# Regrouping the chunk Gram matmuls by head pair across four PSUM banks, with the gate product and first-level transposes moved to other banks

A Trainium2 kernel in raw Bass, reviewed for correctness before it was run.

## The reference

~~~python
import jax, jax.numpy as jnp
from jax import lax
import numpy as np
D_MODEL = 2048
BATCH = 1
SEQ = 256
DEPTH = 1
ATT_HEAD_DIM = 128
ATT_HEADS = D_MODEL // ATT_HEAD_DIM
ATT_KV_HEADS = ATT_HEADS // 4
ATT_GROUP = ATT_HEADS // ATT_KV_HEADS
WINDOW = 128
BLOCK = 128
ROPE_THETA = 10000.0
RWKV_HEAD_DIM = 64
RWKV_HEADS = D_MODEL // RWKV_HEAD_DIM
RWKV_DIM = RWKV_HEADS * RWKV_HEAD_DIM
DECAY_LORA = max(32, int(round(1.8 * D_MODEL ** 0.5 / 32)) * 32)
ICLR_LORA = max(32, int(round(1.8 * D_MODEL ** 0.5 / 32)) * 32)
GATE_LORA = max(32, int(round(0.6 * D_MODEL ** 0.8 / 32)) * 32)
D_FF = 4 * D_MODEL
NORM_EPS = 1e-6
GN_EPS = 64e-5
MASK_VALUE = -1e30
Q_COLS = ATT_HEADS * ATT_HEAD_DIM
KV_COLS = ATT_KV_HEADS * ATT_HEAD_DIM
SHIFT_SIZES = [RWKV_DIM, RWKV_DIM, RWKV_DIM, DECAY_LORA, DECAY_LORA, ICLR_LORA, ICLR_LORA, GATE_LORA]
SHIFT_COLS = sum(SHIFT_SIZES)
IN_SIZES = [Q_COLS, KV_COLS, KV_COLS, SHIFT_COLS, D_MODEL, D_MODEL]
IN_COLS = sum(IN_SIZES)
kernel_name = 'hybrid_swa_rwkv7_sandwich_block'
def _split(t, sizes):
    idx = [int(i) for i in np.cumsum(sizes)[:-1]]
    return jnp.split(t, idx, axis=-1)
def rms_norm(x, gain):
    x32 = x.astype(jnp.float32)
    y = x32 * lax.rsqrt(jnp.mean(x32 * x32, axis=-1, keepdims=True) + NORM_EPS)
    return (y * gain.astype(jnp.float32)).astype(x.dtype)
def rope_tables(T):
    pos = jnp.arange(T, dtype=jnp.float32)
    inv_freq = ROPE_THETA ** (-jnp.arange(0, ATT_HEAD_DIM, 2, dtype=jnp.float32) / ATT_HEAD_DIM)
    ang = pos[:, None] * inv_freq[None, :]
    return jnp.cos(ang), jnp.sin(ang)
def apply_rope(x, cos, sin):
    x1, x2 = jnp.split(x.astype(jnp.float32), 2, axis=-1)
    return jnp.concatenate([x1 * cos - x2 * sin, x2 * cos + x1 * sin], axis=-1).astype(x.dtype)
def banded_gqa_attention(q, k, v, sink):
    B, T = q.shape[0], q.shape[1]
    nb = T // BLOCK
    qb = q.reshape(B, nb, BLOCK, ATT_KV_HEADS, ATT_GROUP, ATT_HEAD_DIM)
    def windows(t):
        tp = jnp.pad(t, ((0, 0), (BLOCK, BLOCK), (0, 0), (0, 0)))
        tp = tp.reshape(B, nb + 2, BLOCK, ATT_KV_HEADS, ATT_HEAD_DIM)
        return jnp.concatenate([tp[:, :-2], tp[:, 1:-1], tp[:, 2:]], axis=2)
    kw, vw = windows(k), windows(v)
    scale = ATT_HEAD_DIM ** -0.5
    s = jnp.einsum('bnqkgd,bnskd->bnkgqs', qb, kw, preferred_element_type=jnp.float32) * scale
    qi = jnp.arange(BLOCK)[:, None]
    sj = jnp.arange(3 * BLOCK)[None, :]
    in_window = jnp.abs(sj - BLOCK - qi) <= WINDOW
    kpos = jnp.arange(nb)[:, None] * BLOCK - BLOCK + jnp.arange(3 * BLOCK)[None, :]
    in_range = (kpos >= 0) & (kpos < T)
    valid = in_window[None, :, :] & in_range[:, None, :]
    s = jnp.where(valid[None, :, None, None], s, MASK_VALUE)
    sink_col = jnp.broadcast_to(
        sink.astype(jnp.float32).reshape(ATT_KV_HEADS, ATT_GROUP)[None, None, :, :, None, None],
        s.shape[:-1] + (1,))
    p = jax.nn.softmax(jnp.concatenate([s, sink_col], axis=-1), axis=-1)[..., :-1]
    o = jnp.einsum('bnkgqs,bnskd->bnqkgd', p.astype(vw.dtype), vw, preferred_element_type=jnp.float32)
    return o.reshape(B, T, ATT_HEADS * ATT_HEAD_DIM)
def centred_token_shift(c, mu):
    prev = jnp.pad(c[:, :-1], ((0, 0), (1, 0), (0, 0)))
    nxt = jnp.pad(c[:, 1:], ((0, 0), (0, 1), (0, 0)))
    return c + mu * (0.5 * (prev + nxt) - c)
def wkv7_scan(r, decay, k, v, a_vec, b_vec, reverse):
    B = r.shape[0]
    xs = tuple(jnp.moveaxis(t, 1, 0) for t in (r, decay, k, v, a_vec, b_vec))
    S0 = jnp.zeros((B, RWKV_HEADS, RWKV_HEAD_DIM, RWKV_HEAD_DIM), jnp.float32)
    def step(S, inp):
        r_t, w_t, k_t, v_t, a_t, b_t = inp
        sa = jnp.einsum('bhij,bhj->bhi', S, a_t)
        S = S * w_t[:, :, None, :] + sa[..., None] * b_t[:, :, None, :] + v_t[..., None] * k_t[:, :, None, :]
        y = jnp.einsum('bhij,bhj->bhi', S, r_t)
        return S, y
    _, ys = lax.scan(step, S0, xs, reverse=reverse)
    return jnp.moveaxis(ys, 0, 1)
def rwkv7_direction(r, k, v, kk, wd, ad, w0, w_up, a0, a_up, k_a, reverse):
    B, T = r.shape[0], r.shape[1]
    heads = lambda t: t.reshape(B, T, RWKV_HEADS, RWKV_HEAD_DIM)
    w_log = -jax.nn.softplus(-(w0.astype(jnp.float32) + jnp.tanh(wd) @ w_up.astype(jnp.float32))) - 0.5
    decay = jnp.exp(-jnp.exp(w_log))
    a = jax.nn.sigmoid(a0.astype(jnp.float32) + ad @ a_up.astype(jnp.float32))
    k_mod = k * (1.0 + (a - 1.0) * k_a.astype(jnp.float32))
    y = wkv7_scan(heads(r), heads(decay), heads(k_mod), heads(v), -kk, kk * heads(a), reverse)
    return y, k_mod
def rwkv7_bidirectional(cols, mu, w0_fwd, w_up_fwd, w0_bwd, w_up_bwd, a0_fwd, a_up_fwd,
                        a0_bwd, a_up_bwd, g_up, k_k, k_a, r_k, ln_x_gain, ln_x_bias):
    c = centred_token_shift(cols.astype(jnp.float32), mu.astype(jnp.float32))
    r, k, v, wd_f, wd_b, ad_f, ad_b, gd = _split(c, SHIFT_SIZES)
    B, T = r.shape[0], r.shape[1]
    heads = lambda t: t.reshape(B, T, RWKV_HEADS, RWKV_HEAD_DIM)
    kk = heads(k * k_k.astype(jnp.float32))
    kk = kk / jnp.maximum(jnp.sqrt(jnp.sum(kk * kk, axis=-1, keepdims=True)), 1e-12)
    y_f, k_f = rwkv7_direction(r, k, v, kk, wd_f, ad_f, w0_fwd, w_up_fwd, a0_fwd, a_up_fwd, k_a, False)
    y_b, k_b = rwkv7_direction(r, k, v, kk, wd_b, ad_b, w0_bwd, w_up_bwd, a0_bwd, a_up_bwd, k_a, True)
    y = y_f + y_b
    mean = jnp.mean(y, axis=-1, keepdims=True)
    var = jnp.mean(jnp.square(y - mean), axis=-1, keepdims=True)
    y = ((y - mean) * lax.rsqrt(var + GN_EPS)).reshape(B, T, RWKV_DIM)
    y = y * ln_x_gain.astype(jnp.float32) + ln_x_bias.astype(jnp.float32)
    k_bonus = heads(0.5 * (k_f + k_b))
    r_k_h = r_k.astype(jnp.float32).reshape(RWKV_HEADS, RWKV_HEAD_DIM)
    bonus = jnp.sum(heads(r) * k_bonus * r_k_h, axis=-1, keepdims=True) * heads(v)
    g = jax.nn.sigmoid(gd) @ g_up.astype(jnp.float32)
    return (y + bonus.reshape(B, T, RWKV_DIM)) * g
def setup_inputs(seed: int = 0) -> dict:
    key = jax.random.key(seed)
    ks = jax.random.split(key, 26)
    f32 = jnp.float32
    nrm = lambda k, shape, scale: scale * jax.random.normal(k, shape, f32)
    gain = lambda k: 1.0 + 0.05 * jax.random.normal(k, (DEPTH, D_MODEL), f32)
    return {
        'x': jax.random.normal(ks[0], (BATCH, SEQ, D_MODEL), f32),
        'norm_pre_mix': gain(ks[1]),
        'w_in': nrm(ks[2], (DEPTH, D_MODEL, IN_COLS), D_MODEL ** -0.5),
        'mu_shift': jax.random.uniform(ks[3], (DEPTH, SHIFT_COLS), f32),
        'attn_sink': nrm(ks[4], (DEPTH, ATT_HEADS), 0.5),
        'w0_fwd': jax.random.uniform(ks[5], (DEPTH, RWKV_DIM), f32, -4.0, 0.5),
        'w_up_fwd': nrm(ks[6], (DEPTH, DECAY_LORA, RWKV_DIM), 0.1),
        'w0_bwd': jax.random.uniform(ks[7], (DEPTH, RWKV_DIM), f32, -4.0, 0.5),
        'w_up_bwd': nrm(ks[8], (DEPTH, DECAY_LORA, RWKV_DIM), 0.1),
        'a0_fwd': nrm(ks[9], (DEPTH, RWKV_DIM), 0.1),
        'a_up_fwd': nrm(ks[10], (DEPTH, ICLR_LORA, RWKV_DIM), 0.1),
        'a0_bwd': nrm(ks[11], (DEPTH, RWKV_DIM), 0.1),
        'a_up_bwd': nrm(ks[12], (DEPTH, ICLR_LORA, RWKV_DIM), 0.1),
        'g_up': nrm(ks[13], (DEPTH, GATE_LORA, RWKV_DIM), GATE_LORA ** -0.5),
        'k_k': 0.85 + nrm(ks[14], (DEPTH, RWKV_DIM), 0.05),
        'k_a': 1.0 + nrm(ks[15], (DEPTH, RWKV_DIM), 0.05),
        'r_k': nrm(ks[16], (DEPTH, RWKV_DIM), 0.1),
        'ln_x_gain': gain(ks[17]),
        'ln_x_bias': nrm(ks[18], (DEPTH, RWKV_DIM), 0.01),
        'w_out': nrm(ks[19], (DEPTH, D_MODEL, D_MODEL), D_MODEL ** -0.5),
        'norm_post_mix': gain(ks[20]),
        'norm_pre_ffn': gain(ks[21]),
        'w_ffn_up': nrm(ks[22], (DEPTH, D_MODEL, D_FF), D_MODEL ** -0.5),
        'w_ffn_down': nrm(ks[23], (DEPTH, D_FF, D_MODEL), D_FF ** -0.5),
        'norm_post_ffn': gain(ks[24]),
    }
def reference(x, norm_pre_mix, w_in, mu_shift, attn_sink, w0_fwd, w_up_fwd, w0_bwd, w_up_bwd,
              a0_fwd, a_up_fwd, a0_bwd, a_up_bwd, g_up, k_k, k_a, r_k, ln_x_gain, ln_x_bias,
              w_out, norm_post_mix, norm_pre_ffn, w_ffn_up, w_ffn_down, norm_post_ffn):
    B, T, _ = x.shape
    cos, sin = rope_tables(T)
    h = x
    for l in range(DEPTH):
        xn = rms_norm(h, norm_pre_mix[l])
        cols = xn @ w_in[l]
        q, k, v, rw_cols, gate_attn, gate_rwkv = _split(cols, IN_SIZES)
        q = apply_rope(q.reshape(B, T, ATT_KV_HEADS, ATT_GROUP, ATT_HEAD_DIM),
                       cos[None, :, None, None, :], sin[None, :, None, None, :])
        k = apply_rope(k.reshape(B, T, ATT_KV_HEADS, ATT_HEAD_DIM),
                       cos[None, :, None, :], sin[None, :, None, :])
        v = v.reshape(B, T, ATT_KV_HEADS, ATT_HEAD_DIM)
        o_attn = banded_gqa_attention(q, k, v, attn_sink[l])
        o_rwkv = rwkv7_bidirectional(rw_cols, mu_shift[l], w0_fwd[l], w_up_fwd[l], w0_bwd[l],
                                     w_up_bwd[l], a0_fwd[l], a_up_fwd[l], a0_bwd[l], a_up_bwd[l],
                                     g_up[l], k_k[l], k_a[l], r_k[l], ln_x_gain[l], ln_x_bias[l])
        merged = (jax.nn.sigmoid(gate_attn.astype(jnp.float32)) * o_attn
                  + jax.nn.sigmoid(gate_rwkv.astype(jnp.float32)) * o_rwkv)
        mix = merged.astype(x.dtype) @ w_out[l]
        h = h + rms_norm(mix, norm_post_mix[l])
        hn = rms_norm(h, norm_pre_ffn[l])
        ff = jnp.square(jax.nn.relu(hn @ w_ffn_up[l])) @ w_ffn_down[l]
        h = h + rms_norm(ff, norm_post_ffn[l])
    return h
_drawn_inputs = setup_inputs
def setup_inputs(seed=0):
    import zlib
    import numpy as np
    out = dict(_drawn_inputs(seed))
    spreads = {}
    factors = {'attn_sink': 8.0, 'a0_fwd': 2.713, 'a0_bwd': 2.847, 'k_k': 3.049, 'ln_x_bias': 8.0}
    for name, (base, spread) in spreads.items():
        noise = np.random.default_rng([zlib.crc32(name.encode()), seed]).standard_normal(out[name].shape)
        drawn = base * np.exp(spread * noise) if base else spread * noise
        out[name] = __import__('jax').numpy.asarray(drawn.astype(out[name].dtype))
    for name, factor in factors.items():
        out[name] = (out[name] * factor).astype(out[name].dtype)
    return out
~~~

## The kernel before

This version passed the check below.

Parts that the change does not touch are left out, as marked.

~~~python
from contextlib import ExitStack
import numpy as np
import concourse.bass as bass
from concourse import mybir
D = 2048
T = 256
P = 128
KT = D // P
HD = 128
KVH = 4
GRP = 4
PAIRS = D // P
DL = 96
GL = 256
FF = 4 * D
EPS = 1e-6
GN_EPS = 64e-5
DECAY_E = float(np.exp(-0.5))
P0SCALE = 2.0 ** 56
LV = 7
Q0, K0, V0 = 0, D, D + 512
SH0 = D + 1024
# ... lines 23 to 26 left out
C_ID, C_GM, C_MEAN, C_HALF, C_SEL = 0, 128, 640, 768, 896
C_SM = C_SEL + 2
C_END = C_SM + P
CA_COS, CA_SIN, CA_MASK, CA_END = 0, 256, 512, 1024
PARAMS_A = ["mu_shift", "w0_fwd", "w0_bwd", "a0_fwd", "a0_bwd"]
PARAMS_B = ["k_k", "k_a", "r_k", "ln_x_gain", "ln_x_bias", "norm_pre_mix", "norm_pre_ffn"]
# ... lines 33 to 73 left out
def block_kernel(nc, I, cst_d, csa_d, lm_d, out_d):
    f32, f32r, i32 = mybir.dt.float32, mybir.dt.float32r, mybir.dt.int32
    ACT, ALU, AX = mybir.ActivationFunctionType, mybir.AluOpType, mybir.AxisListType
    w_in, w_out, w_up, w_dn = I["w_in"][0], I["w_out"][0], I["w_ffn_up"][0], I["w_ffn_down"][0]
    ctx = ExitStack()
    with ctx:
        nbuf = [0]
        def sb(name, shape, dt=f32, stack=ctx):
            return stack.enter_context(nc.sbuf_tensor(name, shape, dt))
        def sig(name, per=1):
            return Sig(ctx.enter_context(nc.semaphore(name)), per)
# ... lines 85 to 98 left out
        PB = [ctx.enter_context(nc.psum_tensor(f"bank{b}", [P, 512], f32)) for b in range(8)]
# ... lines 100 to 122 left out
        G = [sb(f"G{d}", [P, 4, 4, P], stack=rw) for d in range(2)]
        CT = [sb(f"CT{d}", [P, 4, P], f32r, stack=rw) for d in range(2)]
        W = [sb(f"W{d}", [P, 4, P], f32r, stack=rw) for d in range(2)]
        Dm = [sb(f"Dm{d}", [P, 4, P], f32r, stack=rw) for d in range(2)]
        DT = [sb(f"DT{d}", [P, 4, P], f32r, stack=rw) for d in range(2)]
# ... lines 128 to 133 left out
        AR = [sb(f"AR{d}", [P, 2, T], stack=rw) for d in range(2)]
# ... lines 135 to 148 left out
        KB = sb("KB", [P, 4, P], stack=rw)
        rhs = sb("rhs", [P, 4, 64], f32r, stack=rw)
        U = sb("U", [P, 2, 4, 64], stack=rw)
# ... lines 152 to 159 left out
        AS = sb("AS", [P, 2, 2, P], stack=rw)
# ... lines 161 to 165 left out
        acc = sb("acc", [P, 2, D], stack=ffn)
        gain = sb("gain", [P, D], stack=ffn)
        ft = sb("ft", [P, 8, 2, T], f32r, stack=ffn)
        fa = sb("fa", [P, 2, T], stack=ffn)
        fs = sb("fs", [P, 2, T], stack=ffn)
        junk = sb("junk", [P, 8, 512], stack=ffn)
        ffn.close()
        raw_full = [sig(f"raw_full{s}") for s in range(4)]
        w_hi, w_lo, w_used, d_evac = sig("w_hi"), sig("w_lo"), sig("w_used"), sig("d_evac")
        s = {}
        for name, per in dict(
            ld_x=1, ld_c=1, ld_c2=1, ld_p=1, n_sq=8, n_st=2, n_pow=1, x_n=2, x_tp=1, x_hi=1, x_lo=1, prm_ms=1,
            prm_tp=1, prm_ev=1, exp_ms=1,
            k_r1=1, k_r=1, v_tp=1, v_tok=1, q_r1=4, q_r=4, sc=4, sc_m=4, mx=4, mx2=4, neg=4,
            ex=4, esink=4, den=4, rden=4, prn=4, p_tp=4, p_T=4, pv=4, o_ev=4,
            ga_m=4, lo_nb=1, lo_df=1, lo_sh=1, lo_act=1, lo_fin=1, drv=1, zr=1,
            up_ld=1, sh_nb=1, sh_df=1, shifted=1, gate_t=1, sqd=1, ss=1, ssm=1, rs=1, rrep=1, rbc=1, nkk=1, gg=2,
            kAB=1, rkd=1, lw=1, la=1, lg=1, tws=1, decs=2, tas=1, gups=1, scan=2, inv=2, ar=2, tt=2, bhs=2, km1=2, km2=2,
            khs=2, kbs=1, t2=1, vtp=1, vts=1, gram=8, gmask=8, dt0=2, d0p=2, d0=2, ctm=12, wmm=12, wev=12,
            ddm=10, dtm=12, dup=10, dtup=12, kbtp=1, kbs2=1, rhsm=2, rhsc=2, um=2, ue=2, resm=2, rese=2, dum=2, due=2,
            smm=1, sme=1, ym=1, ye=1, mean=1, ycs=1, ysqs=1, var=1, vars=1, vpow=1, vrep=1, vbc=1, bonm=1, bonv=1, asc=1, plc=1,
            y1=1, y2=1, y3=1, y4=1, y5=1,
            mg_hi=1, mg_lo=1, om=1, o_cp=1, ld_h=1, ld_g=1, m_h=1,
            h_n=2, h_tp=1, h_hi=1, h_lo=1, up_re=8, up_sq=8, up_hi=8, up_lo=8, dn=4, dn_acc=4, f_n=1, f_o=1, ld_g2=1, done=1, acc0=1,
        ).items():
            s[name] = sig(name, per)
        CHARGED = [w_lo, d_evac] + [s[n] for n in (
            "k_r1", "q_r1", "k_r", "q_r", "v_tp", "sc", "sc_m", "esink", "p_tp", "p_T", "o_ev", "ga_m", "lg", "y5", "due", "dum",
            "ye", "rese", "y1", "ym", "y3", "sme", "asc", "kbtp", "gate_t", "shifted", "up_sq", "up_re", "dn", "dn_acc", "o_cp")]
        for x in CHARGED:
            x.base = 1
        U_ATT, U_GA, U_LO, U_RW = 0, 24, 40, 46
        U_OUT = U_RW + 4 * PAIRS
        U_FF = U_OUT + 16
        FCH = 8
        def raw_count(u_static):
            if u_static < U_GA:
# ... lines 203 to 206 left out
        def _(sp):
            def load(u_static, u_count, src, n=P, style="B"):
                slot = u_static % 4
                first_gates = isinstance(u_count, int) and u_count < U_GA + 4
# ... lines 211 to 213 left out
                else:
                    dst = raw[:, slot, :].rearrange("p (k c) -> p k c", k=4)
                sp.dma_start(dst, src).then_inc(raw_full[slot].sem, 16)
            def cols(c, n=P):
                return w_in[:, bass.ds(c, n)].rearrange("(k p) c -> p k c", p=P)
# ... lines 219 to 266 left out
            def pair_ups(i):
                if not isinstance(i, int) or i > 0:
                    sp.wait_ge(s["lg"].sem, s["lg"].before(i))
                for j, name in enumerate(("w_up_fwd", "w_up_bwd", "a_up_fwd", "a_up_bwd")):
                    sp.dma_start(upw[0:DL, j, :], I[name][0][:, bass.ds(P * i, P)]).then_inc(s["up_ld"].sem, 16)
                sp.dma_start(upg[:], I["g_up"][0][:, bass.ds(P * i, P)].rearrange("(k p) c -> p k c", p=P)).then_inc(s["up_ld"].sem, 16)
            pair_units(0)
            sp.wait_ge(s["ga_m"].sem, s["ga_m"].n(16))
# ... lines 275 to 302 left out
        def _(act):
            A = nc.scalar
            def cut_hi(u_static, u, half=None):
                if half == 1:
                    A.activation(whi[:, u_static % 2, 1024:], raw[:, u_static % 4, 1024:], ACT.Copy).then_inc(w_hi.sem, 1)
                    return
                slot = u_static % 4
# ... lines 310 to 313 left out
                if half is None:
                    A.activation(whi[:, u_static % 2, :], raw[:, slot, :], ACT.Copy).then_inc(w_hi.sem, 1)
                else:
                    A.activation(whi[:, u_static % 2, 0:1024], raw[:, slot, 0:1024], ACT.Copy)
# ... lines 318 to 329 left out
            def cut_attention(u_static, i=0):
                slot = u_static % 3 if u_static < U_GA else u_static % 4
                act.wait_ge(raw_full[slot].sem, raw_full[slot].n(raw_count(u_static) + 32 * i))
                if u_static >= 2:
                    act.wait_ge(w_used.sem, w_used.n(u_static + 6 * i - 1))
                A.activation(whi[:, u_static % 2, :], raw[:, slot, :], ACT.Copy).then_inc(w_hi.sem, 1)
            def evacuate(j, g, u_static, u):
                act.wait_ge(w_used.sem, w_used.n(u + 1))
                bank = PB[u_static % 2]
                if j == 1:
                    act.wait_ge(s["v_tp"].sem, s["v_tp"].before(g))
                    A.activation(vf[:], bank[:, 0:T], ACT.Copy).then_inc(d_evac.sem, 1)
                    return
                if j == 0:
# ... lines 344 to 348 left out
                A.activation(tokA[0:64, 1, :], bank[64:P, 0:T], ACT.Copy)
                A.activation(tokA[64:P, 1, :], bank[0:64, 0:T], ACT.Copy).then_inc(d_evac.sem, 1)
            def gate_tanh(j, i):
                u = U_GA + j
# ... lines 353 to 355 left out
            def turned(g, h):
                act.wait_ge(s["p_tp"].sem, s["p_tp"].at(g, h + 1))
                A.activation(prT[:].rearrange("p a b -> p (a b)"), PB[5][:, :], ACT.Copy).then_inc(s["p_T"].sem, 1)
            def output(g, h):
                act.wait_ge(s["pv"].sem, s["pv"].at(g, h + 1))
# ... lines 361 to 370 left out
            def step(j, g, hg, u_static, i=0):
# ... lines 372 to 382 left out
                if j == 2 and g is not None:
                    act.wait_ge(s["v_tp"].sem, s["v_tp"].at(g))
                    A.activation(vtok[:].rearrange("p a b -> p (a b)"), PB[2][:, 0:T], ACT.Copy).then_inc(s["v_tok"].sem, 1)
                cut_attention(u_static + 2, i)
                h = (j + 3) % 6
# ... lines 388 to 410 left out
            for j in range(6):
# ... lines 412 to 416 left out
                else:
                    act.wait_ge(s["lo_sh"].sem, s["lo_sh"].n(j))
                A.activation(raw4[0:n, 0, 1:T + 1], PB[u % 2][0:n, 0:T], ACT.Copy).then_inc(d_evac.sem, 1)
                cut_hi(u + 2, u + 2)
                act.wait_ge(s["lo_sh"].sem, s["lo_sh"].n(j + 1))
                if j < 2:
                    A.activation(lact[0:n, j, :], lact[0:n, j, :], ACT.Tanh).then_inc(s["lo_act"].sem, 1)
                elif j >= 4:
                    A.activation(gact[:, j - 4, :], gact[:, j - 4, :], ACT.Tanh, scale=0.5).then_inc(s["lo_act"].sem, 1)
            def dense(j, i):
                u = U_RW + j
# ... lines 428 to 432 left out
                slot = (1, 0, 2, 3)[j]
                A.activation(raw4[:, slot, 1:T + 1], PB[u % 2][:, 0:T], ACT.Copy).then_inc(d_evac.sem, 1)
            def cut_pair(j, i, half=None):
                if i is not None:
# ... lines 437 to 451 left out
                    x = A.activation(ta[d][:], PB[3][:, T * d:T * d + T], ACT.Tanh, scale=0.5,
                                     bias=der[:, bass.ds(32 + 16 * d + n, 1)])
                x.then_inc(s["tas"].sem, 1)
            def squares(n):
                act.wait_ge(s["shifted"].sem, s["shifted"].at(n))
                A.activation(sq, sh[:, 1, :], ACT.Square, scale=pB[:, bass.ds(n, 1)]).then_inc(s["sqd"].sem, 1)
            def key_parts(n):
                A.activation(kA[:], sh[:, 1, :], ACT.Copy, scale=der[:, bass.ds(64 + n, 1)])
                A.activation(kB[:], sh[:, 1, :], ACT.Copy, scale=der[:, bass.ds(80 + n, 1)]).then_inc(s["kAB"].sem, 1)
                A.activation(rk[:], sh[:, 0, :], ACT.Copy, scale=pB[:, bass.ds(32 + n, 1)]).then_inc(s["rkd"].sem, 1)
            def values(n):
                act.wait_ge(s["ym"].sem, s["ym"].before(n))
                act.wait_ge(s["vtp"].sem, s["vtp"].at(n))
                A.activation(Vt[:].rearrange("p a b -> p (a b)"), PB[5][:, 0:T], ACT.Copy).then_inc(s["vts"].sem, 1)
            def pair(i, n, d1, d2):
                w = lambda name, k=None: act.wait_ge(s[name].sem, s[name].at(i, k))
                act.wait_ge(s["y5"].sem, s["y5"].before(i))
                w("lg")
                A.activation(gup[:], PB[4][:, 0:T], ACT.Copy).then_inc(s["gups"].sem, 1)
                A.activation(gt[:], raw4[:, 3, 1:T + 1], ACT.Tanh, scale=0.5).then_inc(s["gate_t"].sem, 1)
                for d in range(2):
                    w("d0p", d + 1)
                    A.activation(Dm[d][:].rearrange("p a b -> p (a b)"), PB[5 + d][:, :], ACT.Copy).then_inc(s["d0"].sem, 1)
                    cut_pair(1, d1, d)
                for l in range(1, LV):
                    for d in range(2):
                        w("wmm", 2 * (l - 1) + d + 1)
                        A.activation(W[d][:].rearrange("p a b -> p (a b)"), PB[4 - d][:, :], ACT.Copy).then_inc(s["wev"].sem, 1)
                        if l == 3 and d == 0 and d1 is not None:
                            dense(2, d1)
                        if l in (3, 4) and d == 1:
                            cut_pair(2, d1, l - 3)
                w("kbtp")
                A.activation(KB[:].rearrange("p a b -> p (a b)"), PB[3][:, :], ACT.Copy).then_inc(s["kbs2"].sem, 1)
                if d1 is not None:
                    dense(3, d1)
                for c in range(2):
                    w("rhsm", c + 1)
                    A.activation(rhs[:].rearrange("p a b -> p (a b)"), PB[4][:, 0:T], ACT.Copy).then_inc(s["rhsc"].sem, 1)
                    if c == 0 and n is not None:
                        decays(n)
                    w("um", c + 1)
                    A.activation(U[:, c, :, :].rearrange("p a b -> p (a b)"), PB[5][:, 0:T], ACT.Copy).then_inc(s["ue"].sem, 1)
                    if c == 0:
                        if n is not None:
# ... lines 497 to 510 left out
                w("ym")
                A.activation(ysb[:], PB[2][:, 0:T], ACT.Copy).then_inc(s["ye"].sem, 1)
                if n is not None:
                    values(n)
# ... lines 515 to 528 left out
            key_parts(0)
            act.wait_ge(s["vtp"].sem, s["vtp"].at(0))
            A.activation(Vt[:].rearrange("p a b -> p (a b)"), PB[5][:, 0:T], ACT.Copy).then_inc(s["vts"].sem, 1)
            dense(0, 1)
            cut_pair(0, 1)
# ... lines 534 to 540 left out
            for k in range(KT):
                A.activation(xT[:, k, 0, :], mrg[:, k, :], ACT.Copy).then_inc(s["mg_hi"].sem, 1)
            act.wait_ge(s["mg_lo"].sem, s["mg_lo"].n(16))
            act.dma_start(gain[:], I["norm_post_mix"].partition_broadcast(P)[:, 0, :]).then_inc(s["ld_g"].sem, 16)
            act.dma_start(hres[:], I["x"][0].rearrange("(b p) c -> p b c", p=P)).then_inc(s["ld_h"].sem, 16)
            with act.Fori(0, 2, 1) as i:
                for j in range(8):
                    cut_hi(U_OUT + j + 2, 8 * i + U_OUT + j + 2)
                    if j % 4 == 3:
# ... lines 550 to 553 left out
                        for b in range(2):
                            A.activation(junk[:, 2 * n + b, :], PB[2 * n + b][:, :], ACT.Square,
                                         accum_out=small[:, bass.ds(16 + 4 * b + n + 2 * i, 1)]).then_inc(s["n_sq"].sem, 1)
            def sumsq(src, norm, col):
                act.wait_ge(s["n_sq"].sem, s["n_sq"].before(norm))
                for b in range(2):
# ... lines 560 to 567 left out
            def chunk(i, last):
                for j in range(16):
# ... lines 570 to 576 left out
                    if j < 8:
                        act.wait_ge(s["up_sq"].sem, s["up_sq"].at(i, j + 1))
                        if j == 0:
                            act.wait_ge(s["dn"].sem, s["dn"].before(i))
                        A.activation(ft[:, j, 0, :], fs[:, j % 2, :], ACT.Copy).then_inc(s["up_hi"].sem, 1)
            with act.Fori(0, FCH - 1, 1) as i:
                chunk(i, False)
# ... lines 584 to 587 left out
        def _(dve):
            V = nc.vector
# ... lines 590 to 612 left out
            def diagonals(norm, col, name):
                dve.wait_ge(s["n_pow"].sem, s["n_pow"].at(norm))
                for b in range(2):
                    V.tensor_scalar(diag[:, b, :], ident, small[:, col + 12 + b:col + 13 + b], None, ALU.mult).then_inc(s[name].sem, 1)
            def lo_parts(hi, lo, banks, col):
                for k in range(KT):
# ... lines 619 to 714 left out
            for d in range(2):
                V.tensor_copy(G[d][:, :, 0, :], ident.unsqueeze(1).to_broadcast([P, 4, P])).then_inc(s["drv"].sem, 1)
            V.memset(zero[:], 0.0).then_inc(s["zr"].sem, 1)
            V.memset(Pd[0][:, :, 0:1], P0SCALE).then_inc(s["zr"].sem, 1)
# ... lines 719 to 736 left out
            dve.wait_ge(s["lo_act"].sem, s["lo_act"].n(4))
            V.tensor_scalar(gact[:], gact[:], 0.5, 0.5, ALU.mult, ALU.add).then_inc(s["lo_fin"].sem, 1)
            def cut_pair(j, i, half=None):
                if i is not None:
# ... lines 741 to 744 left out
            class Prep:
# ... lines 746 to 772 left out
                def products(self, d):
                    w = self.w
                    w("decs", d + 1)
                    for tb in range(2):
                        src = dec[d][:, P * tb:P * tb + P]
                        if d == 0:
                            x = V.tensor_tensor_scan(Pd[0][:, tb, 1:P + 1], src, zero[:], P0SCALE, ALU.mult, ALU.add)
                        else:
                            x = V.tensor_tensor_scan(Pd[1][:, tb, 0:P][:, ::-1], src[:, ::-1], zero[:], P0SCALE, ALU.mult, ALU.add)
                    inc(x, "scan")
                def modified(self):
# ... lines 784 to 795 left out
                def inverse(self, d):
                    incl = Pd[d][:, :, 1:P + 1] if d == 0 else Pd[d][:, :, 0:P]
                    self.w("scan", d + 1)
                    inc(V.reciprocal(blocks(dec[d][:]), incl), "inv")
                def hats(self, d):
                    w = self.w
                    w("tt", d + 1)
                    w("inv", d + 1)
                    inc(V.scalar_tensor_tensor(bh[d][:], ta[d][:], -0.5, dec[d][:], ALU.mult, ALU.mult), "bhs")
                    w("km2", d + 1)
                    w("kbs")
                    inc(V.tensor_tensor(kh[d][:], km[d][:], dec[d][:], ALU.mult), "khs")
            class Gram:
                def __init__(self, n):
                    self.n = n
                    self.w = lambda name, k=None: dve.wait_ge(s[name].sem, s[name].at(n, k))
                def keep(self, m):
                    d, q = m // 4, m % 4
                    self.w("gram", m + 1)
                    V.memset(cells[0:1, m:m + 1], 0.0)
                    mask = cst[:, C_GM + 256 * d:C_GM + 256 * d + 256].bitcast(i32).unsqueeze(1).to_broadcast([P, 2, 256])
                    inc(V.copy_predicated(G[d][:, q, :, :].rearrange("p (a b) c -> p a (b c)", a=2), mask,
                                          PB[3 - q % 2][:, :].rearrange("p (a b) -> p a b", a=2)), "gmask")
                def lasts(self):
                    V.tensor_copy(pl[:, 0:1], Pd[0][:, 0, P:P + 1])
                    inc(V.tensor_copy(pl[:, 1:2], Pd[1][:, 1, 0:1]), "plc")
                def bonus(self):
                    dve.wait_ge(s["y3"].sem, s["y3"].before(self.n))
                    self.w("bonm")
                    inc(V.tensor_tensor(bon[:], PB[6][:, 0:T], v, ALU.mult), "bonv")
            class Tail:
                def __init__(self, i):
                    self.i = i
                    self.w = lambda name, k=None: dve.wait_ge(s[name].sem, s[name].at(i, k))
                    self.col = lambda t, c: t[:, bass.ds(c + i, 1)]
                def centre(self):
                    self.w("ye")
                    self.w("mean")
                    inc(V.tensor_tensor(yc[:], ysb[:], PB[7][:, 0:T], ALU.subtract), "ycs")
                def variance(self):
                    self.w("var")
# ... lines 837 to 1026 left out
        def _(pool):
# ... lines 1028 to 1035 left out
            def prep(n):
# ... lines 1037 to 1046 left out
                for d in range(2):
                    Gp.tensor_tensor(blocks(AR[d][:, 0, :]), blocks(kk[:]), excl[d], ALU.mult).then_inc(s["ar"].sem, 1)
                w("km2", 2)
                w("ss")
                Gp.tensor_tensor(nb[:, 1, :], km[0][:], km[1][:], ALU.add).then_inc(s["kbs"].sem, 1)
                w("kbs")
                w("rkd")
                Gp.tensor_tensor(rk[:], rk[:], nb[:, 1, :], ALU.mult).then_inc(s["t2"].sem, 1)
            def pair(i, n):
                w = lambda name, k=None: pool.wait_ge(s[name].sem, s[name].at(i, k))
                lm = lambda d, l: lmk[:, d, l, :].unsqueeze(1).to_broadcast([P, 4, P])
                for d in range(2):
                    w("gmask", 4 * d + 4)
                    pool.wait_ge(s["dum"].sem, s["dum"].before(i))
                    Gp.tensor_tensor(DT[d][:], G[d][:, :, 0, :], lm(d, 0), ALU.mult).then_inc(s["dt0"].sem, 1)
                    Gp.tensor_tensor(CT[d][:], G[d][:, :, 0, :], lm(d, 1), ALU.mult).then_inc(s["ctm"].sem, 1)
                for l in range(2, LV):
                    for d in range(2):
                        w("wmm", 2 * (l - 2) + d + 1)
                        Gp.tensor_tensor(CT[d][:], G[d][:, :, 0, :], lm(d, l), ALU.mult).then_inc(s["ctm"].sem, 1)
                    if l == 2:
                        pool.wait_ge(s["ym"].sem, s["ym"].before(i))
# ... lines 1069 to 1072 left out
                    if l == 3:
                        w("gate_t")
                        Gp.tensor_tensor(gt[:], gt[:], gup[:], ALU.mult).then_inc(s["gg"].sem, 1)
                        w("gg", 1)
                        Gp.tensor_tensor(gt[:], gt[:], gup[:], ALU.add).then_inc(s["gg"].sem, 1)
                if n is not None:
                    prep(n)
# ... lines 1080 to 1088 left out
        def _(pe):
            M = nc.tensor.matmul
# ... lines 1091 to 1118 left out
            for q in range(3):
                nc.tensor.transpose(PB[7][:, P * q:P * q + P], prow[:, q, :], ident).then_inc(s["prm_tp"].sem, 1)
            def token_tiles(src, banks, ready, free, done, u_static, u):
                products = lambda k2: (pe.wait_ge(s[free].sem, 2 * k2 + 2), unit_b(u_static, u, 2 * k2, 2 * k2 + 2))
                pe.wait_ge(s[ready].sem, 2)
# ... lines 1124 to 1208 left out
            class Prep:
# ... lines 1210 to 1212 left out
                def lora_w(self):
                    n = self.n
                    pe.wait_ge(s["up_ld"].sem, s["up_ld"].n(16 * 5 * n + 80))
                    for q in range(2):
                        x = M(PB[2][:, T * q:T * q + T], upw[0:DL, q, :], lact[0:DL, q, :], start=True, stop=True)
                    inc(x, "lw")
                def lora_a(self):
                    for q in range(2):
                        x = M(PB[3][:, T * q:T * q + T], upw[0:DL, 2 + q, :], lact[0:DL, 2 + q, :], start=True, stop=True)
                    inc(x, "la")
                def squares(self):
                    self.w("sqd")
                    for tb in range(2):
                        x = M(PB[7][:, 2 * tb:2 * tb + 2], sq[:, P * tb:P * tb + P], hsel, start=True, stop=True)
                    inc(x, "ss")
                def norms(self):
                    self.w("rrep")
                    for tb in range(2):
                        x = M(PB[7][:, P * tb:P * tb + P], rep[:, tb, :], ident, start=True, stop=True)
                    inc(x, "rbc")
            class Gram:
                def __init__(self, n):
                    self.n = n
                    self.w = lambda name, k=None: pe.wait_ge(s[name].sem, s[name].at(n, k))
                def values(self):
                    pe.wait_ge(s["due"].sem, s["due"].before(self.n))
                    self.w("shifted")
                    for tb in range(2):
                        x = nc.tensor.transpose(PB[5][:, P * tb:P * tb + P], sh[:, 2, P * tb:P * tb + P], ident)
                    inc(x, "vtp")
                def gate(self):
                    pe.wait_ge(s["rese"].sem, s["rese"].before(self.n))
                    for q in range(2):
                        x = M(PB[4][:, 0:T], upg[:, q, :], gact[:, q, :], start=q == 0, stop=q == 1)
                    inc(x, "lg")
                def gram(self, m):
                    w = self.w
                    d, q = m // 4, m % 4
                    tb, h = q // 2, q % 2
                    if q == 0:
                        w("khs", d + 1)
                        w("bhs", d + 1)
                        w("ar", d + 1)
                    if m >= 2:
                        w("gmask", m - 1)
                    elif m == 0:
                        w("tas")
                    else:
                        w("tws")
                        pe.wait_ge(s["ye"].sem, s["ye"].before(self.n))
                    hp, ts = slice(64 * h, 64 * h + 64), slice(P * tb, P * tb + P)
                    for a, src in enumerate((bh[d], kh[d])):
                        x = M(PB[3 - q % 2][:, T * a:T * a + T], src[hp, ts], AR[d][hp, :, ts], start=True, stop=True)
                    inc(x, "gram")
                def bonus(self):
                    self.w("t2")
                    pe.wait_ge(s["sme"].sem, s["sme"].before(self.n))
                    x = M(PB[6][:, 0:T], ones_half, rk[:], start=True, stop=True)
                    inc(x, "bonm")
            def pair(i, n, d1, d2):
                w = lambda name, k=None: pe.wait_ge(s[name].sem, s[name].at(i, k))
                nx = Prep(n) if n is not None else None
                at = [0]
                def filler(count):
                    k = at[0]
                    at[0] = k + count
                    if k < KT:
                        dense(2, d1, k, min(k + count, KT))
                    if k + count > KT:
                        dense(3, d1, max(k - KT, 0), k + count - KT)
                filler(3)
                for d in range(2):
                    w("dt0", d + 1)
                    if d == 0:
                        w("vts")
                    else:
                        w("bonv")
                    for q in range(4):
                        x = nc.tensor.transpose(PB[5 + d][:, P * q:P * q + P], DT[d][:, q, :].bitcast(f32), ident)
                    inc(x, "d0p")
                    filler(4 if d == 0 else 2)
                def blocks_w(l, d):
                    nn = 2 * (l - 1) + d + 1
                    w("ctm", nn)
                    if l == 1:
                        w("d0", d + 1)
                        if d == 0:
                            w("gups")
                            w("gmask", 8)
                    else:
                        w("dup", nn - 2)
                        w("wev", nn - 2)
                    for q in range(4):
                        x = M(PB[4 - d][:, P * q:P * q + P], CT[d][:, q, :], Dm[d][:, q, :], start=True, stop=True)
                    inc(x, "wmm")
                def blocks_d(l, d):
                    m = 1 << l
                    part = lambda t, q, par: t[:, q, :].rearrange("p (n two m) -> p n two m", two=2, m=m)[:, :, par, :]
                    nn = 2 * (l - 1) + d + 1
                    w("wev", nn)
                    if l == 1:
                        w("d0", 2)
                        if d == 1:
                            pe.wait_ge(s["y1"].sem, s["y1"].before(i))
                    else:
                        w("dtup", nn - 2)
                    bd, bt = (PB[5], PB[6]) if d == 0 else (PB[2], PB[7])
                    if l < LV - 1:
                        for q in range(4):
                            x = M(bd[:, 64 * q:64 * q + 64].rearrange("p (n m) -> p n m", m=m), DT[d][:, q, :], part(W[d], q, d), start=True, stop=True)
                        inc(x, "ddm")
                    for q in range(4):
                        x = M(bt[:, 64 * q:64 * q + 64].rearrange("p (n m) -> p n m", m=m), W[d][:, q, :], part(DT[d], q, 1 - d), start=True, stop=True)
                    inc(x, "dtm")
                for l in range(1, LV):
# ... lines 1328 to 1334 left out
                blocks_d(LV - 1, 1)
                w("wev")
                for d in range(2):
                    ts = slice(P * d, P * d + P)
                    for a, src in enumerate((kh[d], bh[d])):
                        x = nc.tensor.transpose(PB[3][:, P * (2 * d + a):P * (2 * d + a) + P], src[:, ts], ident)
                inc(x, "kbtp")
                w("dup")
# ... lines 1343 to 1345 left out
                for c in range(2):
                    if c == 1:
                        w("rese", 1)
                        w("due", 1)
                        w("sme")
# ... lines 1351 to 1374 left out
                    for d in range(2):
                        tb = c if d == 0 else 1 - c
                        for h in range(2):
                            q, e = 2 * tb + h, 2 * d + h
                            x = M(PB[4][:, 64 * e:64 * e + 64], G[d][:, q, 0, :], U[:, c, e, :], start=False, stop=True, skip_group_check=True)
                    inc(x, "resm")
                    if nx and c == 0:
                        w("kbs2")
                        nx.lora_a()
                    dense(c, d2, *cuts[2])
                    w("rese", c + 1)
                    for d in range(2):
                        tb = c if d == 0 else 1 - c
                        for h in range(2):
                            q, e = 2 * tb + h, 2 * d + h
                            x = M(PB[5][:, T + 64 * e:T + 64 * e + 64], DT[d][:, q, :], rhs[:, e, :], start=True, stop=True)
                    inc(x, "dum")
                    dense(c, d2, *cuts[3])
                    if c == 0:
# ... lines 1394 to 1397 left out
                        for d in range(2):
                            o = PB[6][:, P * d:P * d + P]
                            M(o, KB[:, 2 * d, :], Vt[:, d, :], start=True, stop=False)
                            x = M(o, KB[:, 2 * d + 1, :], U[:, 0, 2 * d:2 * d + 2, :].rearrange("p a b -> p (a b)"), start=False, stop=True)
                        inc(x, "smm")
                        dense(c, d2, 12, KT)
# ... lines 1404 to 1406 left out
                        w("due", 2)
                gram = Gram(n) if n is not None else None
                if gram:
                    gram.values()
                    nx.w("tws")
                for tb in range(2):
                    ts = slice(P * tb, P * tb + P)
                    d2nd = 1 if tb == 0 else 0
                    M(PB[2][:, ts], Sm[:, d2nd, :], AS[:, d2nd, 1, :], start=True, stop=False, skip_group_check=True)
                    for h in range(2):
                        hp, q = slice(64 * h, 64 * h + 64), 2 * tb + h
                        for d in range(2):
                            c = tb if d == 0 else 1 - tb
                            M(PB[2][hp, ts], Vt[:, tb, hp], G[d][:, q, 3, :], start=False, stop=False, skip_group_check=True)
                            x = M(PB[2][hp, ts], U[:, c, 2 * d + h, :], G[d][:, q, 1, :], start=False, stop=d == 1, skip_group_check=True)
                inc(x, "ym")
                if gram:
                    gram.gate()
                    gram.gram(0)
                    nx.w("nkk")
                w("ye")
                x = M(PB[7][:, 0:T], ones_mean, ysb[:], start=True, stop=True)
                inc(x, "mean")
                if gram:
                    gram.gram(1)
                    gram.gram(2)
                w("ysqs")
                for tb in range(2):
                    x = M(PB[7][:, 2 * tb:2 * tb + 2], ysq[:, P * tb:P * tb + P], hsel, start=True, stop=True)
                inc(x, "var")
                if gram:
                    gram.gram(3)
                    gram.gram(4)
                    gram.bonus()
                w("vrep")
                for tb in range(2):
                    x = M(PB[7][:, P * tb:P * tb + P], rep[:, tb, :], ident, start=True, stop=True)
                inc(x, "vbc")
                if gram:
                    for m in range(5, 8):
                        gram.gram(m)
            for j in range(4):
                dense(j, 0)
            pe.wait_ge(s["lo_fin"].sem, s["lo_fin"].n(1))
            pe.wait_ge(s["lo_sh"].sem, s["lo_sh"].n(6))
            p0 = Prep(0)
            p0.lora_w()
            p0.lora_a()
            p0.squares()
            p0.norms()
            g0 = Gram(0)
            g0.values()
            g0.gate()
            for m in range(8):
                g0.gram(m)
                if m == 3:
                    g0.bonus()
            for j in range(2):
                dense(j, 1)
            with pe.Fori(0, PAIRS - 2, 1) as i:
                pair(i, i + 1, i + 1, i + 2)
            pair(PAIRS - 2, PAIRS - 1, PAIRS - 1, None)
            pair(PAIRS - 1, None, None, None)
            pe.wait_ge(s["mg_lo"].sem, s["mg_lo"].n(16))
            with pe.Fori(0, 2, 1) as i:
                for j in range(8):
                    n, kc = j // 4, j % 4
                    if kc == 0:
                        pe.wait_ge(s["o_cp"].sem, s["o_cp"].n(2 * i))
                    x = unit_a(U_OUT + j, 8 * i + U_OUT + j, [xT[:, 4 * kc + k, :, :] for k in range(4)], PB[2 * n:2 * n + 2], kc == 0, kc == 3)
                    if kc == 3:
                        pe.wait_ge(w_used.sem, w_used.n(8 * i + U_OUT + j + 1))
                        pe.sem_inc(s["om"].sem, 1)
            pe.wait_ge(s["o_cp"].sem, s["o_cp"].n(4))
# ... lines 1481 to 1498 left out
INS = ["x", "norm_pre_mix", "w_in", "mu_shift", "attn_sink", "w0_fwd", "w_up_fwd", "w0_bwd", "w_up_bwd", "a0_fwd", "a_up_fwd",
       "a0_bwd", "a_up_bwd", "g_up", "k_k", "k_a", "r_k", "ln_x_gain", "ln_x_bias", "w_out", "norm_post_mix", "norm_pre_ffn",
       "w_ffn_up", "w_ffn_down", "norm_post_ffn"]
def kernel(**inputs):
# ... lines 1503 to 1509 left out
    for name, arr in [(n, _np.ascontiguousarray(inputs[n])) for n in INS] + [("constants", c), ("attn_constants", a), ("level_masks", lm)]:
        arrays[f"in_{name}"] = arr
        aps[name] = nc.dram_tensor(f"in_{name}", arr.shape, _mybir.dt.from_np(arr.dtype), kind="ExternalInput").ap()
    out = nc.dram_tensor("out", (1, T, D), _mybir.dt.float32, kind="ExternalOutput").ap()
# ... lines 1514 to 1517 left out
~~~

## The change

The eight per-head Gram steps become four `heads(g)` steps. Each issues the two heads' half-array products back to back into different banks, so the two 64-row halves of the array can work together. Banks 3/2 and 5/4 alternate, which lets PE run two heads ahead of the masked copies on VectorE. To free banks 4 and 5, the gate product moves to the upper half of bank 6 and the first-level transposes go to banks 3 and 6, with the semaphore counts and waits rewritten to match.

~~~diff
--- before.py
+++ after.py
@@ -180,9 +180,9 @@
             ex=4, esink=4, den=4, rden=4, prn=4, p_tp=4, p_T=4, pv=4, o_ev=4,
             ga_m=4, lo_nb=1, lo_df=1, lo_sh=1, lo_act=1, lo_fin=1, drv=1, zr=1,
             up_ld=1, sh_nb=1, sh_df=1, shifted=1, gate_t=1, sqd=1, ss=1, ssm=1, rs=1, rrep=1, rbc=1, nkk=1, gg=2,
             kAB=1, rkd=1, lw=1, la=1, lg=1, tws=1, decs=2, tas=1, gups=1, scan=2, inv=2, ar=2, tt=2, bhs=2, km1=2, km2=2,
-            khs=2, kbs=1, t2=1, vtp=1, vts=1, gram=8, gmask=8, dt0=2, d0p=2, d0=2, ctm=12, wmm=12, wev=12,
+            khs=2, kbs=1, t2=1, vtp=1, vts=1, gram=4, gmask=8, dt0=2, d0p=2, d0=2, ctm=12, wmm=12, wev=12,
             ddm=10, dtm=12, dup=10, dtup=12, kbtp=1, kbs2=1, rhsm=2, rhsc=2, um=2, ue=2, resm=2, rese=2, dum=2, due=2,
             smm=1, sme=1, ym=1, ye=1, mean=1, ycs=1, ysqs=1, var=1, vars=1, vpow=1, vrep=1, vbc=1, bonm=1, bonv=1, asc=1, plc=1,
             y1=1, y2=1, y3=1, y4=1, y5=1,
             mg_hi=1, mg_lo=1, om=1, o_cp=1, ld_h=1, ld_g=1, m_h=1,
@@ -466,13 +466,13 @@
             def pair(i, n, d1, d2):
                 w = lambda name, k=None: act.wait_ge(s[name].sem, s[name].at(i, k))
                 act.wait_ge(s["y5"].sem, s["y5"].before(i))
                 w("lg")
-                A.activation(gup[:], PB[4][:, 0:T], ACT.Copy).then_inc(s["gups"].sem, 1)
+                A.activation(gup[:], PB[6][:, T:2 * T], ACT.Copy).then_inc(s["gups"].sem, 1)
                 A.activation(gt[:], raw4[:, 3, 1:T + 1], ACT.Tanh, scale=0.5).then_inc(s["gate_t"].sem, 1)
                 for d in range(2):
                     w("d0p", d + 1)
-                    A.activation(Dm[d][:].rearrange("p a b -> p (a b)"), PB[5 + d][:, :], ACT.Copy).then_inc(s["d0"].sem, 1)
+                    A.activation(Dm[d][:].rearrange("p a b -> p (a b)"), PB[3 + 3 * d][:, :], ACT.Copy).then_inc(s["d0"].sem, 1)
                     cut_pair(1, d1, d)
                 for l in range(1, LV):
                     for d in range(2):
                         w("wmm", 2 * (l - 1) + d + 1)
@@ -810,13 +810,14 @@
                     self.n = n
                     self.w = lambda name, k=None: dve.wait_ge(s[name].sem, s[name].at(n, k))
                 def keep(self, m):
                     d, q = m // 4, m % 4
-                    self.w("gram", m + 1)
+                    bank = PB[(3 if m // 2 % 2 == 0 else 5) - m % 2]
+                    self.w("gram", m // 2 + 1)
                     V.memset(cells[0:1, m:m + 1], 0.0)
                     mask = cst[:, C_GM + 256 * d:C_GM + 256 * d + 256].bitcast(i32).unsqueeze(1).to_broadcast([P, 2, 256])
                     inc(V.copy_predicated(G[d][:, q, :, :].rearrange("p (a b) c -> p a (b c)", a=2), mask,
-                                          PB[3 - q % 2][:, :].rearrange("p (a b) -> p a b", a=2)), "gmask")
+                                          bank[:, :].rearrange("p (a b) -> p a b", a=2)), "gmask")
                 def lasts(self):
                     V.tensor_copy(pl[:, 0:1], Pd[0][:, 0, P:P + 1])
                     inc(V.tensor_copy(pl[:, 1:2], Pd[1][:, 1, 0:1]), "plc")
                 def bonus(self):
@@ -1240,30 +1241,33 @@
                     for tb in range(2):
                         x = nc.tensor.transpose(PB[5][:, P * tb:P * tb + P], sh[:, 2, P * tb:P * tb + P], ident)
                     inc(x, "vtp")
                 def gate(self):
-                    pe.wait_ge(s["rese"].sem, s["rese"].before(self.n))
+                    pe.wait_ge(s["sme"].sem, s["sme"].before(self.n))
                     for q in range(2):
-                        x = M(PB[4][:, 0:T], upg[:, q, :], gact[:, q, :], start=q == 0, stop=q == 1)
+                        x = M(PB[6][:, T:2 * T], upg[:, q, :], gact[:, q, :], start=q == 0, stop=q == 1)
                     inc(x, "lg")
-                def gram(self, m):
+                def heads(self, g):
                     w = self.w
-                    d, q = m // 4, m % 4
-                    tb, h = q // 2, q % 2
-                    if q == 0:
+                    d, tb = g // 2, g % 2
+                    if tb == 0:
                         w("khs", d + 1)
                         w("bhs", d + 1)
                         w("ar", d + 1)
-                    if m >= 2:
-                        w("gmask", m - 1)
-                    elif m == 0:
+                    if g >= 2:
+                        w("gmask", 2 * g - 2)
+                    elif g == 0:
                         w("tas")
-                    else:
                         w("tws")
                         pe.wait_ge(s["ye"].sem, s["ye"].before(self.n))
-                    hp, ts = slice(64 * h, 64 * h + 64), slice(P * tb, P * tb + P)
+                    else:
+                        w("vts")
+                        pe.wait_ge(s["rese"].sem, s["rese"].before(self.n))
+                    ts = slice(P * tb, P * tb + P)
                     for a, src in enumerate((bh[d], kh[d])):
-                        x = M(PB[3 - q % 2][:, T * a:T * a + T], src[hp, ts], AR[d][hp, :, ts], start=True, stop=True)
+                        for h in range(2):
+                            hp, bank = slice(64 * h, 64 * h + 64), PB[(3 if g % 2 == 0 else 5) - h]
+                            x = M(bank[:, T * a:T * a + T], src[hp, ts], AR[d][hp, :, ts], start=True, stop=True)
                     inc(x, "gram")
                 def bonus(self):
                     self.w("t2")
                     pe.wait_ge(s["sme"].sem, s["sme"].before(self.n))
@@ -1284,21 +1288,22 @@
                 for d in range(2):
                     w("dt0", d + 1)
                     if d == 0:
                         w("vts")
+                        w("gmask", 6)
                     else:
                         w("bonv")
+                        w("gups")
                     for q in range(4):
-                        x = nc.tensor.transpose(PB[5 + d][:, P * q:P * q + P], DT[d][:, q, :].bitcast(f32), ident)
+                        x = nc.tensor.transpose(PB[3 + 3 * d][:, P * q:P * q + P], DT[d][:, q, :].bitcast(f32), ident)
                     inc(x, "d0p")
                     filler(4 if d == 0 else 2)
                 def blocks_w(l, d):
                     nn = 2 * (l - 1) + d + 1
                     w("ctm", nn)
                     if l == 1:
                         w("d0", d + 1)
                         if d == 0:
-                            w("gups")
                             w("gmask", 8)
                     else:
                         w("dup", nn - 2)
                         w("wev", nn - 2)
@@ -1421,31 +1426,28 @@
                             x = M(PB[2][hp, ts], U[:, c, 2 * d + h, :], G[d][:, q, 1, :], start=False, stop=d == 1, skip_group_check=True)
                 inc(x, "ym")
                 if gram:
                     gram.gate()
-                    gram.gram(0)
                     nx.w("nkk")
                 w("ye")
                 x = M(PB[7][:, 0:T], ones_mean, ysb[:], start=True, stop=True)
                 inc(x, "mean")
                 if gram:
-                    gram.gram(1)
-                    gram.gram(2)
+                    gram.heads(0)
                 w("ysqs")
                 for tb in range(2):
                     x = M(PB[7][:, 2 * tb:2 * tb + 2], ysq[:, P * tb:P * tb + P], hsel, start=True, stop=True)
                 inc(x, "var")
                 if gram:
-                    gram.gram(3)
-                    gram.gram(4)
+                    gram.heads(1)
                     gram.bonus()
                 w("vrep")
                 for tb in range(2):
                     x = M(PB[7][:, P * tb:P * tb + P], rep[:, tb, :], ident, start=True, stop=True)
                 inc(x, "vbc")
                 if gram:
-                    for m in range(5, 8):
-                        gram.gram(m)
+                    gram.heads(2)
+                    gram.heads(3)
             for j in range(4):
                 dense(j, 0)
             pe.wait_ge(s["lo_fin"].sem, s["lo_fin"].n(1))
             pe.wait_ge(s["lo_sh"].sem, s["lo_sh"].n(6))
@@ -1456,11 +1458,11 @@
             p0.norms()
             g0 = Gram(0)
             g0.values()
             g0.gate()
-            for m in range(8):
-                g0.gram(m)
-                if m == 3:
+            for g in range(4):
+                g0.heads(g)
+                if g == 1:
                     g0.bonus()
             for j in range(2):
                 dense(j, 1)
             with pe.Fori(0, PAIRS - 2, 1) as i:
~~~

## The check

The check is the build for the chip, then a run in the instruction-level simulator with its race detector on. The run must end, and the outputs must be finite and agree with the reference within bounds. The ways it can end:

A. it passes
B. a data race: two accesses to the same memory (SBUF, PSUM or DRAM) that nothing orders, a PSUM bank conflict among them
C. a semaphore race: a wait that different increments can meet, or an increment or clear that is not ordered with a wait and can change what the wait sees
D. deadlock or hang: instructions wait on each other for ever, whether the build finds the cycle, the simulator stops, or the run times out
E. NaN or inf turns up in an output or on the way
F. wrong values: finite, but they differ from the reference by more than the check allows
G. a read of memory that was never written or still holds another tile's data, or an access out of bounds
H. the build refuses the kernel: no space, an operand or instruction that the hardware rules do not allow, or a check of the builder such as low-precision accumulation
I. the chip stops the program with an error

## The review, before the run

**Gram index map.** `heads(g)` writes bank `(3 if g % 2 == 0 else 5) - h`. `keep(m)` reads `(3 if m // 2 % 2 == 0 else 5) - m % 2`, with `m = 2g + h`. For m = 0..7 both give 3, 2, 5, 4, 3, 2, 5, 4. The direction and block indices agree as well: m = 6 is g = 3, d = 1, tb = 1, h = 0. Both 256-column halves of each bank are written, so `copy_predicated` reads no stale columns.

**Counts.** `gram=4` matches one increment per `heads`, and `keep` waits for `m // 2 + 1`, at most 4. The increment sits on the last of four matmuls. The Trainium skill's TensorE page says matmuls complete in program order, so it covers both banks. Two row tiles writing one bank would collide, but the two heads use different banks.

**Reuse inside a Gram.** g = 2 waits for `gmask` 2 (m = 0, 1, banks 3/2). g = 3 waits for `gmask` 4 (m = 2, 3, banks 5/4). Both are exact.

**First use, per bank.**
- Bank 3: `tas` covers the LoRA product.
- Bank 2: `tws`, and `ye` of the previous pair.
- Bank 5: `vts` covers the value transposes, and `values()` already waited for `due`.
- Bank 4: `rese` of the previous pair.

**Transposes and levels.**
- d = 0 goes to bank 3. Its last Gram reader is m = 4, and `w("gmask", 6)` covers it.
- d = 1 goes to bank 6 after `bonv` and `gups`.
- ACT copies `PB[3 + 3 * d]`, which matches.
- `blocks_w(1,0)` uses bank 4 after `gmask` 8.
- `blocks_w(1,1)` uses bank 3 after `d0` 2, so after Dm[0] was copied.
- `blocks_d(1,0)` uses banks 5 and 6 after `d0` 2, with the `gmask` 8 and `gups` waits earlier in PE order.
- The `gups` wait dropped from `blocks_w` now stands earlier on the same engine.

**Bank 6, the place that deserves the least trust.** The gate sits in columns T:2T and the bonus in 0:T.
- The gate waits for the previous `sme`. Its two-matmul accumulation ends before the bonus's `start=True` clears the bank's bits, and data is not cleared.
- ACT's `gups` read must not meet PE's bonus write. In steady state ACT waits for `y5` of the previous pair. That should follow `vbc`, which PE issues after the bonus.
- For pair 0, `y5` is charged and gives no order. ACT's `dense(0, 1)` should instead wait for PE work issued after the prologue bonus.
- DVE's `bonv` read and ACT's `gups` read of this bank may be unordered. They touch disjoint columns and neither writes, so this is not a data race. The Trainium skill's PSUM page does count simultaneous reads by two engines as a collision on silicon. Whether the simulator flags it is open.

**Deadlock.** DVE's call order is not shown.
- PE now offers m = 0, 1 after `mean`, m = 2, 3 after `var`, and m = 4..7 after `vbc`. Previously m = 4 was available before PE waited for `vrep`.
- `keep(0..3)` ahead of `variance()` is still harmless, provided `ysqs` is issued before `keep(2)`.
- A cycle needs `keep(4)` ahead of whatever DVE owes `vrep`, or `keep(2)` ahead of `ysqs`. Either order would put masked copies in front of the normalisation's critical path, which is unlikely.
- `gups` waits only for the earlier tail and `lg`, and ACT does it before waiting for `d0p`. PE's earlier wait therefore closes no loop.

**Prologue.** `sme`, `rese` and `ye` are charged, so their `before(0)` waits pass. Attention's readers of these banks are behind `lo_fin` and `shifted`. DVE's `bonus` and keeps can be met in any sensible order, since `heads(2)` needs only `gmask` 2.

**Other checks.** G is overwritten only after a `gram` increment, and PE issues those after `ym` has read G. The loads into `upg` still gate on `lg`. Operands, dtypes and sums are unchanged, so the numerics hold.

Chances: A 0.75, B 0.09, C 0.02, D 0.08, E 0.01, F 0.03, G 0.01, H 0.01, I 0.00.

Forecast: A.

## The result

The version failed with a data race.

~~~text
PsumBankConflict: PSUM bank conflict (core 0): Activation READ(bank6) and the earlier DVE READ(bank6) both use PSUM bank 6, partitions 0-31, and nothing orders them: the earlier instruction is DVE instruction #365 and engine Activation is only synchronized with DVE instructions through #364. Two engines may not access one 2048-byte PSUM bank within the same 32-partition quadrant at the same time, reads included and whether or not their bytes overlap (here partitions 0-127 on DVE and 0-127 on Activation): the bank is one single-ported RAM per partition and the hardware does not arbitrate. On trn2 the NEFF runs to completion and NRT reports TRAINIUM_NC_ERROR_TYPE_PSUM_COLLISION (NRT_EXEC_COMPLETED_WITH_ERR, code 1004), a colliding read can return corrupted data and a colliding Activation or DVE write is mostly dropped; measured for every pairing of a PE write, an Activation read or write and a DVE read or write in one block, clean across quadrants and across banks. Order the two with a semaphore wait, or put them on different banks. (neuron-cc's scheduler fences such pairs, in a pass concourse does not run; Tile serializes the accesses to each PSUM bank.)
Prior Instruction I-2403 : DVE TensorTensor wait:S[bonm]>=1 out=[dt.float32@bon_set:[[256, 128], [1, 256]]] in=[dt.float32@bank6_set:[[512, 128], [1, 256]], dt.float32@sh_set+512:[[768, 128], [1, 256]]] op=AluOpType.mult  update:S[bonv]++1
Current Instruction I-1045 : ACT Activation wait:S[lg]>=R[Activation_tmp_1042] out=[dt.float32@gup_set:[[256, 128], [1, 256]]] in=[dt.float32@bank6_set+256:[[512, 128], [1, 256]], 0, 1, 0] func=ActivationFunctionType.Copy  update:S[gups]++1
~~~

## The repair

A later version passed the same check. Against the failing version:

~~~diff
--- before.py
+++ after.py
@@ -461,18 +461,19 @@
                 A.activation(rk[:], sh[:, 0, :], ACT.Copy, scale=pB[:, bass.ds(32 + n, 1)]).then_inc(s["rkd"].sem, 1)
             def values(n):
                 act.wait_ge(s["ym"].sem, s["ym"].before(n))
                 act.wait_ge(s["vtp"].sem, s["vtp"].at(n))
                 A.activation(Vt[:].rearrange("p a b -> p (a b)"), PB[5][:, 0:T], ACT.Copy).then_inc(s["vts"].sem, 1)
             def pair(i, n, d1, d2):
                 w = lambda name, k=None: act.wait_ge(s[name].sem, s[name].at(i, k))
                 act.wait_ge(s["y5"].sem, s["y5"].before(i))
                 w("lg")
+                w("bonv")
                 A.activation(gup[:], PB[6][:, T:2 * T], ACT.Copy).then_inc(s["gups"].sem, 1)
                 A.activation(gt[:], raw4[:, 3, 1:T + 1], ACT.Tanh, scale=0.5).then_inc(s["gate_t"].sem, 1)
                 for d in range(2):
                     w("d0p", d + 1)
                     A.activation(Dm[d][:].rearrange("p a b -> p (a b)"), PB[3 + 3 * d][:, :], ACT.Copy).then_inc(s["d0"].sem, 1)
                     cut_pair(1, d1, d)
                 for l in range(1, LV):
                     for d in range(2):
                         w("wmm", 2 * (l - 1) + d + 1)
~~~

## Why

**The fault.** The change moves the gate product into the bank that already holds the bonus product. PE now writes the gate to `PB[6][:, T:2 * T]`, and ACT evacuates it with `A.activation(gup[:], PB[6][:, T:2 * T], ACT.Copy)`. The bonus stays in columns 0:T of the same bank, and DVE reads it with `V.tensor_tensor(bon[:], PB[6][:, 0:T], v, ALU.mult)`, which increments `bonv`. Bank 6 therefore has two readers on two engines. Before the change ACT read the gate from bank 4, so this pair of reads never shared a bank.

**What ACT waits for.** Ahead of the copy, `pair` on ACT shows two waits.
- `act.wait_ge(s["y5"].sem, s["y5"].before(i))` gives no order for the first pair, because `y5` is in `CHARGED`.
- `w("lg")` says that PE has finished the gate and the PE work before it. In the prologue `g0.gate()` comes before the loop that calls `g0.bonus()`, so `lg` can rise before the bonus matmul has run.

Neither wait mentions DVE's read. PE's `w("bonv")` before the d = 1 transposes holds PE only, and ACT meets its effect at `w("d0p", 2)`, which stands after the `gups` copy.

**How the message arises.** The DVE instruction waits for `S[bonm]>=1`. `bonm` is uncharged and has one increment per pair, so this is the bonus of pair 0, issued in the prologue. The ACT instruction waits on `lg` with a register value, so it stands in a loop. It must be trip 0. To reach trip 1, ACT passes `d0p` 2 of pair 0, which PE signals only after `bonv`, and that would order it after this DVE read. The tool reports the same gap: the read is DVE instruction #365, and ACT is synchronized with DVE only through #364.

The two reads use columns 0:256 and 256:512 on all 128 partitions. The bytes are disjoint, but they lie in one bank and in the same quadrants, which is what the checker tests.

**The repair.** It is one line, `w("bonv")` between `w("lg")` and the copy. Pair i's ACT read now follows the DVE read of pair i's bonus, in the prologue case and on every later trip. This is a true ordering and does not merely silence the check. Because `bonv` follows `bonm`, the same wait also places ACT's read after PE's bonus write in that bank.

The opposite direction already held. PE waits for `gups` in `pair` before it issues the next bonus, so the next DVE read comes after ACT's copy. Nothing else in the change was altered: the head regrouping, the `gram` counts, the bank alternation and the moved transposes stayed as they were.

**Not settled.** The output shows one conflict. Whether later trips were unordered without the repair is not shown: that depends on where DVE's bonus stands relative to the work that leads to `y5`, and those lines are left out. Which wait brought ACT up to DVE #364 is also left out.

## On a chip

Yes, if the two reads overlap in time; the tool found nothing in the failing version that orders them. The Trainium skill's PSUM page reports that a ScalarE read together with a VectorE read of one bank and quadrant raised `PSUM_COLLISION` even at disjoint columns, that the run completes with status 1004, and that colliding reads mostly return wrong data. This kernel was not run on a chip.

## The review in hindsight

The review reached the exact pair of instructions and then dismissed it: "They touch disjoint columns and neither writes, so this is not a data race." That judges by bytes and by writes. The sentence after it cites the rule that simultaneous reads of one bank collide, and the review then left open whether the simulator flags the pair, although the check counts a PSUM bank conflict among the data races. That should have made B the forecast; it got 0.09 instead.

The order was also left at "may be unordered", although the printed code settles much of it. `y5` is charged, so it gives pair 0 nothing. `lg` comes from `g0.gate()`, which precedes `g0.bonus()`. No printed ACT wait before the copy names `bonv`. The `vbc` and `dense(0, 1)` arguments in the same section concern PE's bonus write, and they were never carried over to DVE's read of its result.

The index map and the `gram` counts were traced correctly, and the repaired version passed without touching them.

## What to carry to other kernels

When a product moves into a PSUM bank that already holds another, list every engine that reads or writes any column of that bank and find the wait that orders each pair, reads against reads included. A semaphore for one half of the bank need not say anything about the reader of the other half. Check the first trip by itself: a wait whose count the precharge alone meets passes there without ordering anything, so the prologue needs its own chain.
